# A change to a kernel

A Trainium2 kernel in raw Bass. Each change is traced through the code before it is run; then its result is given, and at the end why.

## The inputs

From the reference program:

~~~python
D_MODEL = 1024
BATCH = 1
SEQ = 256
DEPTH = 1
NORM_EPS = 1e-6
N_BRANCHES = 4
BRANCH_WIDTH = 512
D_FF = 4 * D_MODEL
Q_BLOCK = 128
DN_HEADS = 4
DN_HEAD_DIM = 128
DN_CONV = 4
DN_CHUNK = 64
MLA_HEADS = 4
MLA_Q_RANK = 256
MLA_KV_RANK = 128
MLA_NOPE = 128
MLA_ROPE = 64
MLA_V = 128
MLA_QK_DIM = MLA_NOPE + MLA_ROPE
ROPE_THETA = 10000.0
SG_GROUPS = 4
SG_GROUP_DIM = 128
SG_CHUNK = 128
FOX_HEADS = 4
FOX_HEAD_DIM = 128
IN_SPLITS = (
    3 * DN_HEADS * DN_HEAD_DIM,
    DN_HEADS * DN_HEAD_DIM,
    DN_HEADS,
    DN_HEADS,
    MLA_Q_RANK,
    MLA_KV_RANK,
    MLA_ROPE,
    SG_GROUPS * SG_GROUP_DIM,
    SG_GROUPS * SG_GROUP_DIM,
    3 * FOX_HEADS * FOX_HEAD_DIM,
    FOX_HEADS,
    N_BRANCHES * D_MODEL,
)
D_IN = sum(IN_SPLITS)
DEPTH_2 = 2
PLE_DIM = 256
N_EVEN = (DEPTH_2 + 1) // 2
N_ODD = DEPTH_2 // 2
SSD_HEADS = 16
SSD_HEAD_DIM = 64
SSD_INNER = SSD_HEADS * SSD_HEAD_DIM
SSD_GROUPS = 2
SSD_HPG = SSD_HEADS // SSD_GROUPS
SSD_STATE = 128
def setup_inputs(seed=0):
    out = dict(first_inputs(seed))
    for name, value in second_inputs(seed + 1).items():
        if name != "x":
            out[name + "_2"] = value
    return out
def setup_inputs(seed=0):
    import zlib
    import numpy as np
    out = dict(_drawn_inputs(seed))
    spreads = {}
    factors = {'mla_q_norm_g': 5.233,
     'mla_kv_norm_g': 3.37,
     'mla_qk_q_g': 5.053,
     'mla_qk_k_g': 5.242,
     'fox_q_norm_g': 4.035,
     'fox_k_norm_g': 4.323,
     'ssd_conv_b_2': 8.0,
     'ssd_d_2': 47.886,
     'ssd_norm_w_2': 200.0,
     'b_qkv_2': 8.0,
     'attn_sinks_2': 8.0,
     'b_o_2': 5.099,
     'b_ple_gate_2': 8.0,
     'dn_a_log': 32.6,
     'sg_v_norm_g': 3.476,
     'dn_dt_bias': 8.0,
     'dn_out_norm_g': 3.189}
    for name, (base, spread) in spreads.items():
        noise = np.random.default_rng([zlib.crc32(name.encode()), seed]).standard_normal(out[name].shape)
        drawn = base * np.exp(spread * noise) if base else spread * noise
        out[name] = jnp.asarray(drawn.astype(out[name].dtype))
    for name, factor in factors.items():
        out[name] = (out[name] * factor).astype(out[name].dtype)
    return out
~~~

## The kernel

This version passes the check below. Parts that the changes do not touch are left out, as marked.

~~~python
from contextlib import ExitStack
import numpy as np
import concourse.bass as bass
from concourse import mybir
F32 = mybir.dt.float32
F32R = mybir.dt.float32r
I32 = mybir.dt.int32
ACT = mybir.ActivationFunctionType
ALU = mybir.AluOpType
AX_X = mybir.AxisListType.X
P = 128
TOK = 256
# ... lines 13 to 27 left out
SSD_H, SSD_D, SSD_N, SSD_G = 16, 64, 128, 2
# ... lines 29 to 179 left out
def build(nc, a, out):
    chunks, units = gemm_plan()
    turns = turn_plan()
# ... lines 183 to 187 left out
    with ctx:
# ... lines 189 to 197 left out
        XThi, XTlo = XT[:, 0], XT[:, 1]
# ... lines 199 to 218 left out
        ones = con("ones")
# ... lines 220 to 247 left out
        nlf = sb("nlf", [P, NT, 4], where=m1)
        ea = sb("ea", [P, 4], where=m1)
        gcs = sb("gcs", [P, 4, 4], where=m1)
        gex = sb("gex", [P, 3, NT, 4], where=m1)
# ... lines 252 to 359 left out
        still = dn[:, 11, 0:W // 2].bitcast(mybir.dt.bfloat16)
# ... lines 361 to 364 left out
        acc = ctx.enter_context(nc.psum_tensor("acc", [P, 2, NT, BANK], F32))
        pm = ctx.enter_context(nc.psum_tensor("pm", [P, 4, BANK], F32))
        def d_sq(j):
            return pm[:, 2 * j:2 * j + 2, :].rearrange("p a b -> p (a b)")
# ... lines 369 to 380 stand in the diff
        def evac_at(name):
            return evac[chunks[name][0] % 2], chunks[name][6]
        arrived, per_slot = [], [0] * RAW
        for u, (w, k, nk, c0, width) in enumerate(units):
# ... lines 385 to 439 left out
        def _(sp_):
# ... lines 441 to 458 left out
            sp_.wait_ge(S["x_end"], 3)
            sp_.dma_start(rows_out[:, :, 0:W], X[:, :, 0:W]).then_inc(S["out_done"], 16)
            for j, (t, at, n) in enumerate(((0, W, W), (1, W, HW), (1, W + HW, HW))):
                sp_.wait_ge(S["x_end"], 4 + j)
                sp_.dma_start(rows_out[:, t, at:at + n], X[:, t, at:at + n]).then_inc(S["out_done"], 16)
            sp_.wait_ge(S["out_done"], 64)
        @block.gpsimd
        def _(pool):
            nc.gpsimd.memset(still[:], 1.0).then_inc(S["still"], 1)
            for u, (w, k, nk, c0, width) in enumerate(units):
                if u in (begun("fg1_4", 0), begun("fg1_5", 0)):
                    t = int(u == begun("fg1_5", 0))
                    pool.wait_ge(S["t_pe"], turns["x7"][0] + 4)
                    pool.wait_ge(S["ln_in"], 16 * 5 * 2)
                    nc.gpsimd.tensor_tensor(X[:, t, :], X[:, t, :], lnr[:, 1, :], ALU.add).then_inc(S["x7_b"], 1)
                pool.wait_ge(S["w_hi"], u + 1)
                nc.gpsimd.tensor_tensor(piece(wlo, u), piece(raw, u), piece(whi, u).bitcast(F32),
                                        ALU.subtract).then_inc(S["w_lo"], 1)
        @block.scalar
        def _(act):
            seq = [0]
            def link(ins):
                seq[0] += 1
                ins.then_inc(S["act_seq"], 1)
                act.wait_ge(S["act_seq"], seq[0])
            def fn(out_, in_, func, **k):
                return nc.scalar.activation(out_, in_, func, **k)
            def logs():
                nc.scalar.preload_act_table_set("natural_log_exp_and_others")
            split = [0]
            def high_halves(until):
                while split[0] < min(until, len(units)):
                    u = split[0]
# ... lines 492 to 496 left out
                    split[0] += 1
            def ready(name):
                high_halves(landed(name) + AHEAD)
                act.wait_ge(S["w_used"], landed(name))
            def leave(name, out_, func=ACT.Copy):
                ready(name)
                view = accF(name) if chunks[name][5] == "F" else accT(name)
                fn(out_, view, func).then_inc(evac_at(name)[0], 1)
            def turn(name, hi, gain=None, first=0, stop=None):
                g0, n, nf = turns[name]
                for g in range(first, n if stop is None else stop):
# ... lines 508 to 510 left out
                    if gain is None:
                        fn(hi[:, 2 * g:2 * g + k, :], bank, ACT.Copy).then_inc(S["t_hi"], 1)
                    else:
                        for f in range(k):
                            last = fn(hi[:, 2 * g + f, :], bank[:, f, :], ACT.Copy, scale=gain(2 * g + f))
                        last.then_inc(S["t_hi"], 1)
            def turn_half(name, hi, t, h, bias=None):
                g = turns[name][0] + 2 * t + h
                act.wait_ge(S["t_pe"], g + 1)
                bank = pm[:, g % 4, :].rearrange("p (f t) -> p f t", t=P)
                if bias is None:
                    last = fn(hi[:, 4 * h:4 * h + 4, t * P:(t + 1) * P], bank, ACT.Copy)
# ... lines 523 to 528 stand in the diff
                turn_half(name, hi, t, 1)
            def rstd(out_, in_, n, eps, k=1):
                link(fn(out_, in_, ACT.Ln, scale=1.0 / n, bias=eps))
                return fn(out_, out_, ACT.Exp, scale=-0.5)
            act.dma_start(ct[:, 0:HEAD_COLS], a["consts"][:, 0:HEAD_COLS]).then_inc(S["id_in"], 16)
# ... lines 534 to 558 left out
            fn(onesR[:], ones, ACT.Copy)
# ... lines 560 to 569 left out
            ready("abc")
            act.wait_ge(S["sp_in"], 1)
            act.wait_ge(S["c_in"], 48)
            fn(ea[:], headv("dn_a_log"), ACT.Exp)
            fn(sp_y[:, :, 0:8], sp_y[:, :, 0:8], ACT.Exp, scale=-1.0)
            fn(beta[:], accT("abc")[:, :, 4:8], ACT.Exp, scale=-1.0).then_inc(S["sp_e"], 1)
            nc.scalar.preload_act_table_set("natural_log")
            act.wait_ge(S["dn_l2"], 1)
            sums = pm[:].rearrange("p a b -> p (a b)")
            link(fn(sums, sums, ACT.Ln, bias=eps6))
            logs()
            fn(sums, sums, ACT.Exp, scale=-0.5).then_inc(S["dn_rn"], 1)
            act.wait_ge(S["dn_g"], 1)
            fn(abc[:], accT("abc")[:, :, 0:ABC], ACT.Copy).then_inc(evac_at("abc")[0], 1)
            link(silu(2))
# ... lines 585 to 592 stand in the diff
                fn(by_tile(d_br[diag(j)]), own(2, j), ACT.Copy)
            act.wait_ge(S["dn_e0"], 1)
            fn(d_e, d_e, ACT.Exp).then_inc(S["dn_e"], 1)
            fn(d_egr, pm[:, 0:2, :].rearrange("p a b -> p (a b)"), ACT.Exp).then_inc(S["dn_egr"], 1)
            leave("fq", fx[:, :, 0:W])
# ... lines 598 to 610 left out
            fn(rs1[:, 0:16], rs1[:, 0:16], ACT.Exp, scale=-0.5).then_inc(S["f_rn"], 1)
# ... lines 612 to 627 left out
            fn(rs1[:, 16:28], rs1[:, 16:28], ACT.Exp, scale=-0.5).then_inc(S["s_rn"], 1)
# ... lines 629 to 648 left out
            act.wait_ge(S["t_lo"], turns["oa"][0] + turns["oa"][1])
# ... lines 650 to 774 left out
            fn(sp_y[:], sp_y[:], ACT.Exp, scale=-1.0).then_inc(S["dt_e"], 1)
# ... lines 776 to 785 left out
            fn(eac[:], acs[:, 1:3, :], ACT.Exp).then_inc(S["s_eac"], 1)
# ... lines 787 to 798 left out
            for hb in range(8):
                act.wait_ge(S["b_e0"], hb + 1)
                row = pm[:, row_bank(hb), :]
                fn(row, row, ACT.Exp).then_inc(S["b_e"], 1)
# ... lines 803 to 818 left out
            def load_rows(i):
                for j, n in enumerate(("ln_mix_g", "ln_mix_b", "ln_ffn_g", "ln_ffn_b", "b_ple_gate")):
                    act.dma_start(lnr[:, j, :], a[f"{n}{i}"].partition_broadcast(P)).then_inc(S["ln_in"], 16)
            act.wait_ge(S["t_lo"], turns["y"][0] + turns["y"][1])
# ... lines 823 to 825 left out
            def layer_norm(n, t):
                act.wait_ge(S["ln_sum"], 2 * n + t + 1)
                rstd(rs[:, t:t + 1], moments[:, t, 1:2], 1, eps5).then_inc(S["ln_rs"], 1)
            def centre(t):
                for c in range(2):
                    x = pm[:, (turns["x7"][0] + 2 * t + c) % 4, :]
                    fn(x, x, ACT.Identity, scale=-1.0, bias=moments[:, t, 0:1]).then_inc(S["x7_c"], 1)
            def feed_forward(i):
# ... lines 834 to 859 left out
                for c in range(DFF2 // HW):
                    k = DFF2 // HW * i + c
                    high_halves(landed(f"fg{i}_{c}") + AHEAD)
                    act.wait_ge(*evac_at(f"fg{i}_{c}"))
                    fn(sg[:], sg[:], ACT.Silu).then_inc(S["h_g"], 1)
                    high_halves(landed(f"fu{i}_{c}") + AHEAD)
                    act.wait_ge(S["h_x"], k + 1)
                    fn(Hhi[:, 2 * c:2 * c + 2, :], hm, ACT.Copy).then_inc(S["h_hi"], 1)
# ... lines 868 to 878 left out
                def sigmoid(part, view):
                    act.wait_ge(S["g_x"], 2 * i + part + 1)
                    fn(view, view, ACT.Sigmoid).then_inc(S["g_s"], 1)
# ... lines 882 to 894 left out
            act.dma_start(bv[:], a["b_v"].partition_broadcast(P)).then_inc(S["q_in"], 16)
            act.dma_start(bo[:], a["b_o"].partition_broadcast(P)).then_inc(S["q_in"], 16)
# ... lines 897 to 911 left out
            key_copy(0).then_inc(S["a_kd"], 1)
# ... lines 913 to 916 left out
            key_copy(3).then_inc(S["a_kd"], 1)
# ... lines 918 to 943 left out
        def _(v):
            seq = [0]
            V = nc.vector
            def link(ins):
                seq[0] += 1
                ins.then_inc(S["dve_seq"], 1)
                v.wait_ge(S["dve_seq"], seq[0])
            def turn(name, hi, lo, gain=None, first=0, stop=None):
                g0, n, nf = turns[name]
                for g in range(first, n if stop is None else stop):
                    k = min(2, nf - 2 * g)
                    v.wait_ge(S["t_hi"], g0 + g + 1)
                    bank = pm[:, (g0 + g) % 4, 0:k * TOK].rearrange("p (f t) -> p f t", t=TOK)
                    if gain is None:
                        V.tensor_tensor(lo[:, 2 * g:2 * g + k, :], bank, hi[:, 2 * g:2 * g + k, :].bitcast(F32),
                                        ALU.subtract).then_inc(S["t_lo"], 1)
                    else:
                        for f in range(k):
                            last = V.scalar_tensor_tensor(
                                out=lo[:, 2 * g + f, :], in0=bank[:, f, :], scalar=gain(2 * g + f),
                                in1=hi[:, 2 * g + f, :].bitcast(F32), op0=ALU.mult, op1=ALU.subtract)
                        last.then_inc(S["t_lo"], 1)
            def turn_half(name, hi, lo, t, h, bias=None):
                g = turns[name][0] + 2 * t + h
                bank = pm[:, g % 4, :].rearrange("p (f t) -> p f t", t=P)
                part = slice(4 * h, 4 * h + 4), slice(t * P, (t + 1) * P)
                if bias is None:
                    v.wait_ge(S["t_hi"], g + 1)
# ... lines 972 to 983 stand in the diff
            def variance(out_, sums, n, eps):
                return V.tensor_scalar(out_, sums, 1.0 / n, eps, ALU.mult, ALU.add)
            def refine(out_, r, x, y):
                link(V.tensor_tensor(y, x, r, ALU.mult))
                link(V.scalar_tensor_tensor(out=y, in0=y, scalar=-0.5, in1=r, op0=ALU.mult, op1=ALU.mult))
                return V.scalar_tensor_tensor(out=out_, in0=y, scalar=1.5, in1=r, op0=ALU.add, op1=ALU.mult)
            def half_variance(first, n, sums, count, eps, sign=1.0):
                return V.tensor_scalar(rv[:, first:first + n], sums, -0.5 * sign / count, -0.5 * sign * eps, ALU.mult, ALU.add)
# ... lines 992 to 1025 left out
            sums, z = acc[:, 1, 1, 0:NT], acc[:, 1, 1, NT:2 * NT]
            link(V.tensor_scalar(sums, ss[:, 0:NT], -0.5 / D, -0.5e-6, ALU.mult, ALU.add))
            for t in range(NT):
                last = V.tensor_scalar(z[:, t:t + 1], sums[:, t:t + 1], rs[:, t:t + 1], rs[:, t:t + 1], ALU.mult, ALU.mult)
# ... lines 1030 to 1034 left out
            v.wait_ge(S["t_lo"], turns["x0"][0] + 4)
# ... lines 1036 to 1073 left out
            for j, name in enumerate(("dq", "dk", "dv")):
# ... lines 1075 to 1094 left out
                else:
                    v.wait_ge(S["dn_sqh"], j)
                    V.tensor_tensor(head_part(BRlo, j - 1), d_sq(j - 1), head_part(BRhi, j - 1).bitcast(F32),
                                    ALU.subtract).then_inc(S["dn_sql"], 1)
# ... lines 1099 to 1102 left out
            link(V.scalar_tensor_tensor(out=gf, in0=gf, scalar=-1.0,
                                        in1=headv("fox_f_bias").unsqueeze(1).to_broadcast([P, NT, 4]),
                                        op0=ALU.mult, op1=ALU.subtract))
# ... lines 1106 to 1111 left out
            last.then_inc(S["sp_in"], 1)
            v.wait_ge(S["sp_e"], 1)
            free = acc[:, chunks["abc"][0] % 2, 0, ABC + DN_H + 4:BANK]
            softplus = softplus_tail(logit[:, :, 0:8], sp_y[:, :, 0:8], 8, free, 0, 16)
            V.tensor_copy(nlf[:], softplus[:, :, 4:8])
            link(V.scalar_tensor_tensor(out=dng[:], in0=softplus[:, :, 0:4], scalar=-1.0,
                                        in1=ea[:].unsqueeze(1).to_broadcast([P, NT, 4]), op0=ALU.mult, op1=ALU.mult))
            plus = free[:, 0:NT * 4].rearrange("p (t h) -> p t h", t=NT)
            link(V.tensor_scalar(plus, beta[:], 1.0, None, ALU.add))
            V.reciprocal(beta[:], plus).then_inc(S["dn_g"], 1)
            v.wait_ge(S["dn_rn"], 1)
            V.scalar_tensor_tensor(out=qT, in0=pm[:, 0:2, :].rearrange("p a b -> p (a b)"), scalar=DH ** -0.5,
# ... lines 1124 to 1134 stand in the diff
                    i = h * NT + t
                    for j in range(2):
# ... lines 1137 to 1143 stand in the diff
            for i in range(2):
                last = V.scalar_tensor_tensor(out=pm[:, i, :], in0=d_e, scalar=1.0, in1=pm[:, i, :],
                                              op0=ALU.min, op1=ALU.mult)
            last.then_inc(S["dn_lt"], 1)
            v.wait_ge(S["dn_lt"], 1)
            v.wait_ge(S["dn_egr"], 1)
            V.tensor_tensor(d_lt, pm[:, 0, :], d_br, ALU.mult)
            V.tensor_tensor(by_tile(d_at), by_tile(pm[:, 1, :]), con("tri64c").unsqueeze(1).to_broadcast([P, 8, 64]),
                            ALU.mult).then_inc(S["dn_lt"], 1)
            v.wait_ge(S["dn_lt"], 2)
# ... lines 1154 to 1156 left out
            V.tensor_tensor(by_tile(d_y), con("identc").unsqueeze(1).to_broadcast([P, 8, 64]), by_tile(d_t1),
                            ALU.subtract).then_inc(S["dn_y1"], 1)
            v.wait_ge(S["dn_kv"], 1)
            kp = ht(pm[:, 0:2, :].rearrange("p a b -> p (a b)"))
            vp = ht(pm[:, 2:4, :].rearrange("p a b -> p (a b)"))
            V.tensor_tensor(ht(d_kbe), kp, heads_of(gex[:, 2]), ALU.mult)
            V.tensor_tensor(ht(d_kdec), kp, heads_of(gex[:, 1]), ALU.mult)
# ... lines 1164 to 1179 left out
            for s in range(1, 6):
# ... lines 1181 to 1186 left out
                if s < 5:
                    q, x = two_banks(1, d_x)
                    V.tensor_tensor(x, x, q, ALU.subtract).then_inc(S["dn_xn"], 1)
# ... lines 1190 to 1289 left out
            V.tensor_tensor(BRlo[:, branch_tiles(2), :].rearrange("p a b -> p (a b)"), spatial,
                            BRhi[:, branch_tiles(2), :].rearrange("p a b -> p (a b)").bitcast(F32),
                            ALU.subtract).then_inc(S["s_lo"], 1)
# ... lines 1293 to 1343 left out
            def output_low1(st):
                v.wait_ge(S["a_hi"], st + 1)
                V.tensor_tensor(heads_tiles(BRlo, st), pm[:, 2 * (st % 2), :], heads_tiles(BRhi, st).bitcast(F32),
                                ALU.subtract).then_inc(S["a_lo"], 1)
# ... lines 1348 to 1375 left out
            for c in range(DFF // HW):
# ... lines 1377 to 1387 left out
                V.tensor_tensor(FFlo[:, 2 * c:2 * c + 2, :], f1s, FFhi[:, 2 * c:2 * c + 2, :].bitcast(F32),
                                ALU.subtract).then_inc(S["f1_lo"], 1)
# ... lines 1390 to 1446 left out
            sums = pm[:, 3, 2 * P:2 * P + 3 * SSD_H].rearrange("p (k h) -> p k h", k=3)
            link(V.tensor_copy(acs[:, 0:2, :], sums[:, 0:2, :]))
            V.tensor_tensor(acs[:, 2, :], sums[:, 2, :], acs[:, 0, :], ALU.subtract).then_inc(S["s_acc"], 1)
# ... lines 1450 to 1550 left out
            def first_half(n, at, turned, t):
                v.wait_ge(S["ln_sum"], 2 * n + t + 1)
                link(half_variance(t, 1, moments[:, t, 1:2], 1, 1e-5))
                v.wait_ge(S["ln_in"], 16 * 5 * (n // 2 + 1))
                link(centred(n, at, turned, t, 0))
                v.wait_ge(S["ln_rs"], 2 * n + t + 1)
                refine_columns(t, 1)
                scaled(at, turned, t, 0)
            def layer_norm(n, at, products, turned):
                for c, name in enumerate(products):
# ... lines 1561 to 1567 left out
                    else:
                        v.wait_ge(S["t_half"], n + 1)
# ... lines 1570 to 1597 left out
            def feed_forward(i):
                for c in range(DFF2 // HW):
                    k = DFF2 // HW * i + c
                    v.wait_ge(S["w_used"], landed(f"fg{i}_{c}"))
                    if k:
                        v.wait_ge(S["h_x"], k)
                    link(V.tensor_copy(sg[:], accB(f"fg{i}_{c}", 1)))
                    V.tensor_tensor(sg[:], accB(f"fg{i}_{c}", 0), sg[:], ALU.add)\
                        .then_inc(evac_at(f"fg{i}_{c}")[0], 1)
                    v.wait_ge(S["w_used"], landed(f"fu{i}_{c}"))
                    if k:
                        v.wait_ge(S["h_lo"], k)
# ... lines 1610 to 1613 left out
                    v.wait_ge(S["h_g"], k + 1)
                    V.tensor_tensor(hm, hm, sg[:], ALU.mult).then_inc(S["h_x"], 1)
                    v.wait_ge(S["h_hi"], k + 1)
                    V.tensor_tensor(Hlo[:, 2 * c:2 * c + 2, :], hm, Hhi[:, 2 * c:2 * c + 2, :].bitcast(F32),
                                    ALU.subtract).then_inc(S["h_lo"], 1)
                if i == 1:
                    v.wait_ge(S["x7_b"], 2)
                layer_norm(2 * i + 1, 2, (f"fd{i}_0", f"fd{i}_1"), ("x5", "x8")[i])
                def gate(part, c):
# ... lines 1623 to 1625 left out
                    V.tensor_tensor(gate, gate, lnr[:, 4, cols].unsqueeze(1).to_broadcast([P, NT, W]), ALU.add)\
                        .then_inc(S["g_x"], 1)
                    v.wait_ge(S["g_s"], 2 * i + part + 1)
# ... lines 1629 to 1631 left out
                    last.then_inc(S["x_end"], 1)
                    v.wait_ge(S["x_end"], 2 * i + part + 1)
                    V.engine_nop().then_inc(evac_at(name)[0], 1)
                def gate_piece(j):
                    t, at, n = ((0, W, W), (1, W, HW), (1, W + HW, HW))[j]
                    gate, cols = last_gate(j), slice(at, at + n)
                    V.tensor_tensor(gate, gate, lnr[:, 4, cols], ALU.add).then_inc(S["g_x"], 1)
                    v.wait_ge(S["g_s"], 4 + j)
                    v.wait_ge(*evac_at("pw1_1"))
                    link(V.tensor_tensor(gate, gate, pwt[:, 1, t, at - W:at - W + n], ALU.mult))
                    V.tensor_tensor(X[:, t, cols], gate, X[:, t, cols], ALU.add).then_inc(S["x_end"], 1)
# ... lines 1643 to 1648 left out
                else:
                    v.wait_ge(S["t_half"], 5)
                    gate_piece(0)
                    v.wait_ge(S["t_half"], 6)
# ... lines 1653 to 1678 left out
            def output_low(st):
                v.wait_ge(S["a_o"], st + 5)
                link(V.tensor_copy(AThi[:, st, :], pm[:, 2 * (st % 2), 0:TOK]))
                V.tensor_tensor(ATlo[:, st, :], pm[:, 2 * (st % 2), 0:TOK], AThi[:, st, :].bitcast(F32),
                                ALU.subtract).then_inc(S["a_lo"], 1)
# ... lines 1684 to 1687 left out
            v.wait_ge(S["q_in"], 32)
# ... lines 1689 to 1700 left out
            def layer_norm_by_tile():
                def moments_of(t):
                    summed(2, "x7", t)
                    v.wait_ge(S["ln_sum"], 2 * 2 + t + 1)
                    link(half_variance(t, 1, moments[:, t, 1:2], 1, 1e-5, -1.0))
                def root(t):
                    v.wait_ge(S["ln_rs"], 2 * 2 + t + 1)
                    refine_columns(t, 1, -1.0)
                def unbiased(t, c):
                    cols = slice(c * W, (c + 1) * W)
                    v.wait_ge(S["x7_c"], 2 * t + c + 1)
                    V.scalar_tensor_tensor(out=X[:, t, cols], in0=staged("x7", t, c), scalar=rs[:, t:t + 1],
                                           in1=lnr[:, 0, cols], op0=ALU.mult, op1=ALU.mult).then_inc(S["xh"], 1)
                def bias(f):
                    return bcol("ln_mix_b", f)
                v.wait_ge(S["x7_t"], 1)
                residual(2, "ao0c", "x7", 0, 0).then_inc(S["x7_f"], 1)
                v.wait_ge(S["x7_f"], 1)
                V.bn_stats(stats[:, 0, 0, :], staged("x7", 0, 0))
                v.wait_ge(S["t_half"], 3)
                residual(2, "ao1c", "x7", 1, 0).then_inc(S["x7_f"], 1)
                v.wait_ge(S["x7_f"], 2)
# ... lines 1723 to 1726 left out
                v.wait_ge(S["ln_in"], 16 * 5 * 2)
# ... lines 1728 to 1745 left out
        def _(pe):
# ... lines 1747 to 1758 left out
            def turn_half(name, n, t, h):
                g = turns[name][0] + 2 * t + h
                pe.wait_ge(S["xh"], 4 * n + 2 * t + h + 1)
# ... lines 1762 to 1768 left out
            def turned(name):
                return lambda j: (S["t_lo"], turns[name][0] + j + 1)
# ... lines 1771 to 1786 left out
            def tiles_apart(name, hi, lo, half, between={}, apart=APART, ready=None):
# ... lines 1788 to 1790 left out
                for t in range(NT):
                    for u in range(end - apart, end):
                        if (t, u - end + apart) in between:
                            between[t, u - end + apart]()
                        if ready is not None:
                            pe.wait_ge(*ready(t, u - first))
# ... lines 1797 to 1801 left out
                    if t == 0 and half:
                        last.then_inc(S["t_half"], 1)
            def units_B(name, us, ready):
                n, first, _, kt, width, _, _ = chunks[name]
                for u in us:
                    pe.wait_ge(S["w_hi"], u + 1)
                    for i in range(units[u][2]):
                        k = 2 * UK * (u - first) + i
                        if ready is not None and i % UK == 0:
                            pe.wait_ge(*ready(k // UK))
# ... lines 1812 to 1824 left out
            def product(name, hi, lo, start=0, stop=None, ready=None, used=1):
                n, first, end, kt, width, mode, left = chunks[name]
                begins, ends = name not in CONTINUED, name not in PARTIAL
                if start == 0:
                    enter(name)
                us = range(first + start, end if stop is None else first + stop)
                if mode == "B":
                    last = units_B(name, us, ready)
                    if used:
                        last.then_inc(S["w_used"], used)
                    return
                for u in us:
                    pe.wait_ge(S["w_lo"], u + 1)
                    for i in range(units[u][2]):
                        k = STEP[mode] * (u - first) + i
                        if ready is not None and i % UK == 0:
                            pe.wait_ge(*ready(k // UK))
                        wh, wl = piece(whi, u)[:, i, :], piece(wlo, u)[:, i, :]
                        done, opens = ends and k == kt - 1, begins and k == 0
                        if mode == "T":
                            for t in range(NT):
                                tok = slice(t * P, (t + 1) * P)
                                o = acc[:, n % 2, t, 0:width]
                                T.matmul(o, hi[:, k, tok], wh, start=opens, stop=False)
                                T.matmul(o, hi[:, k, tok], wl, start=False, stop=False)
                                last = T.matmul(o, lo[:, k, tok], wh, start=False, stop=done)
                        else:
                            for f in range(width // P):
                                o = acc[:, n % 2, f // 2, (f % 2) * TOK:(f % 2 + 1) * TOK]
                                fs = slice(f * P, (f + 1) * P)
                                T.matmul(o, wh[:, fs], hi[:, k, :], start=opens and f % 2 == 0, stop=False,
                                         skip_group_check=True)
                                T.matmul(o, wh[:, fs], lo[:, k, :], start=False, stop=False, skip_group_check=True)
                                last = T.matmul(o, wl[:, fs], hi[:, k, :], start=False, stop=done,
                                                skip_group_check=True)
                    if used:
                        last.then_inc(S["w_used"], used)
            def mm(o, lhs, rhs, start=True, stop=True, **k):
                return T.matmul(o, lhs, rhs, start=start, stop=stop, **k)
# ... lines 1864 to 1870 left out
            pe.wait_ge(S["still"], 1)
# ... lines 1872 to 1898 left out
            def high_part(j):
                pe.wait_ge(S["w_hi"], first_dq + j + 1)
                pe.wait_ge(S["t_hi"], turns["x0"][0] + j + 1)
                raw_part(whi, BRhi, j, starts=j == 0)
                pe.wait_ge(S["t_lo"], turns["x0"][0] + j + 1)
# ... lines 1904 to 1926 left out
            product("dk", XThi, XTlo, 0, 3, ready=turned("x1"))
# ... lines 1928 to 1938 left out
            for i in range(4):
                tiles = slice(2 * i, 2 * i + 2)
                mm(pm[:, i, :], onesR[:], BRhi[:, tiles, :].rearrange("p f t -> p (f t)"), stop=False)
                last = mm(pm[:, i, :], onesR[:], BRlo[:, tiles, :].rearrange("p f t -> p (f t)"), start=False)
            last.then_inc(S["dn_l2"], 1)
            from_x("z")
            pe.wait_ge(S["dn_qkn"], 1)
            pe.wait_ge(S["dn_g"], 1)
            both = [ap.rearrange("p t h -> p (t h)") for ap in (dng[:], nlf[:])]
# ... lines 1948 to 1956 stand in the diff
                    row_of(flat(i), gcs[:, t, h:h + 1])
                    last = row_of(flat(2 * BANK + i), beta[:, t, h:h + 1])
            last.then_inc(S["dn_rows"], 1)
            from_x("fq", 2, 4)
            from_x("fk", 0, 1)
            pe.wait_ge(S["dn_qkn"], 1)
            pe.wait_ge(S["dn_e0"], 1)
            pe.wait_ge(S["dn_egr"], 1)
            for h in range(4):
                for t in range(NT):
                    i = (h * NT + t) * P
                    for j in range(2):
                        at, cols = i // 2, slice(i + 64 * j, i + 64 * j + 64)
                        mm(pm[diag(j), 0, at:at + 64], kT[:, cols], kT[:, cols])
                        last = mm(pm[diag(j), 1, at:at + 64], kT[:, cols], qT[:, cols])
            last.then_inc(S["dn_kk"], 1)
            from_x("fk", 1, 3)
            pe.wait_ge(S["dn_lt"], 2)
# ... lines 1975 to 1977 left out
            last.then_inc(S["dn_kv"], 1)
# ... lines 1979 to 1981 left out
            def half(name, hi, lo, u, i, used=1):
# ... lines 1983 to 1989 left out
                if mode == "F":
                    for f in range(width // P):
                        o = acc[:, n % 2, f // 2, (f % 2) * TOK:(f % 2 + 1) * TOK]
                        fs = slice(f * P, (f + 1) * P)
                        T.matmul(o, wh[:, fs], hi[:, k, :], start=k == 0 and f % 2 == 0, stop=False,
                                 skip_group_check=True)
                        T.matmul(o, wh[:, fs], lo[:, k, :], start=False, stop=False, skip_group_check=True)
                        last = T.matmul(o, wl[:, fs], hi[:, k, :], start=False, stop=k == kt - 1,
                                        skip_group_check=True)
# ... lines 1999 to 2091 left out
            def score1(st):
# ... lines 2093 to 2096 left out
                if st < 2:
                    def wide(first):
                        for t in range(NT):
                            for j in range(2):
                                h, n = 2 * st + j, P * (t + 1)
                                last = mm(scores(st)[:, j, P * t:P * t + n], mT[:, h, t * P:(t + 1) * P],
                                          mT[:, 4 + h, 0:n], start=first and t == 0, stop=not first,
                                          skip_group_check=True)
                        return last
                    def rotary(first):
                        for t in range(NT):
                            for j in range(2):
                                r, n = slice(ROPE * j, ROPE * (j + 1)), P * (t + 1)
                                last = mm(scores(st)[:, j, P * t:P * t + n], mR[r, st, t * P:(t + 1) * P],
                                          mR[r, 2 + st, 0:n], start=first and t == 0, stop=not first,
                                          skip_group_check=True)
# ... lines 2113 to 2274 left out
            mm(pm[:, 3, 2 * P + 2 * SSD_H:2 * P + 3 * SSD_H], ones, da[:, 0, :]).then_inc(S["s_ac"], 1)
# ... lines 2276 to 2295 left out
            def heads_out(hb):
# ... lines 2297 to 2300 left out
                for r in range(4):
                    at = (4 * half + r) * SSD_D
                    x = (b % 2) * W + at
                    last = mm(pm[:, 2, at:at + SSD_D], em[:, hb % 4, r, :], xdt[:, b // 2, x:x + SSD_D])
# ... lines 2305 to 2324 left out
            def from_short(name, start=0, stop=None):
                product(name, BYhi[:, KD:], BYlo[:, KD:], start, stop, ready=lambda j: (S["c_lo"], j // 2 + 1))
# ... lines 2327 to 2331 left out
            product("mo0b", BYhi[:, 0:KD], BYlo[:, 0:KD], ready=turned("y"))
            tiles_apart("mo1b", BYhi[:, 0:KD], BYlo[:, 0:KD], True)
            def feed_forward(i):
                a_turn, b_turn = (("x4", "x5"), ("x7", "x8"))[i]
                def p_turned(t, j):
                    return turned(("p0", "p1")[i])(0)
                if i == 0:
                    tiles_apart(f"pw{i}_0", PThi, PTlo, False, {(1, 0): lambda: turn_tile(a_turn, 2 * i, 0)}, 1, p_turned)
                    tiles_apart(f"pw{i}_1", PThi, PTlo, False, {(1, 0): lambda: turn_half(a_turn, 2 * i, 1, 0)}, 1, p_turned)
# ... lines 2341 to 2347 stand in the diff
                tiles_apart(f"fd{i}_1", Hhi, Hlo, True, {(1, APART): lambda: turn_tile(b_turn, 2 * i + 1, 0)},
                            APART + 1)
                def second_tile():
                    turn_half(b_turn, 2 * i + 1, 1, 0)
                    ahead = f"pg{i}_1"
# ... lines 2353 to 2355 left out
                tiles_apart(f"pg{i}_0", XThi, XTlo, False,
                            {(1, 0): second_tile, (1, 1): lambda: turn_half(b_turn, 2 * i + 1, 1, 1)},
                            ready=lambda t, j: turned(b_turn)(2 * t + j // 2))
# ... lines 2359 to 2361 left out
            pe.wait_ge(S["x_end"], 1)
            turn("x6", X, stop=2)
            product("pg0_1", XThi, XTlo, 3)
            product("aq0a", XThi[:, 0:4], XTlo[:, 0:4], ready=turned("x6"))
            product("aka", XThi[:, 0:4], XTlo[:, 0:4], 0, 1)
            pe.wait_ge(S["x_end"], 2)
            turn("x6", X, first=2)
            product("aka", XThi[:, 0:4], XTlo[:, 0:4], 1)
            product("aq0", XThi[:, 4:8], XTlo[:, 4:8], ready=lambda j: turned("x6")(2 + j))
# ... lines 2371 to 2373 left out
            def score(st):
                if st >= 2:
                    pe.wait_ge(S["a_lo"], st + 3)
                if st == 2:
                    pe.wait_ge(S["a_kd"], 2)
# ... lines 2379 to 2381 left out
                for j in range(2):
                    r = slice(64 * j, 64 * j + 64)
                    keys = akr[r, kv // 2, :] if kv % 2 == j else akd[r, kv, :]
                    mm(scores_sinks(st)[:, j, 1:P + 1], aqT[r, st, 0:P], keys[:, 0:P])
                    last = mm(scores_sinks(st)[:, j, P + 1:3 * P + 1], aqT[r, st, P:TOK], keys)
# ... lines 2387 to 2443 left out
            pe.wait_ge(S["a_kd"], 1)
# ... lines 2445 to 2476 left out
            last_rows(0, 1, 0).then_inc(S["x7_t"], 1)
            last_rows(1, 1, 0).then_inc(S["t_half"], 1)
# ... lines 2479 to 2484 left out
            pe.wait_ge(S["x7_f"], 1)
# ... lines 2486 to 2490 left out
            pe.wait_ge(S["x7_f"], 2)
# ... lines 2492 to 2494 left out
            def stay_warm(count):
                for _ in range(count):
                    T.matmul(acc[:, chunks["fg1_0"][0] % 2, 0, :], onesR[:],
                             AThi[:, 0:2, :].rearrange("p k t -> p (k t)"), start=True, stop=True)
# ... lines 2499 to 2509 stand in the diff
                pe.wait_ge(S["w_lo"], u + 1)
                last = unit_T("pg1_1", u, XThi, XTlo, 0)
            last.then_inc(S["t_half"], 1)
            for h in range(2):
                if h == 1:
# ... lines 2515 to 2524 left out
                if h == 0:
                    last.then_inc(S["t_half"], 1)
# ... lines 2527 to 2566 left out
~~~

## The check

Each version is built for the chip and then run in the instruction-level simulator with its race detector on. The run must end, and the outputs must be finite and agree with the reference within bounds. A version can fail by a data race, a semaphore race, a deadlock, NaN or inf, wrong values, a read of memory that it has not written, or a refusal by the build. The simulator fills memory that was never written with NaN and refuses most reads of bytes that still belong to an earlier tile.

## Change 1, to the kernel above

~~~diff
--- before.py
+++ after.py
@@ -369,12 +369,12 @@
         def head_part(t, j):
             return t[:, 4 * j:4 * j + 4, :].rearrange("p f t -> p (f t)")
         names = """p0_in f_rows x_in x1_in id_in r_in c_in k_in w_hi w_lo w_used evac0 evac1 t_pe t_hi t_lo rstd rs_col rs_row rs_sb g_in g_col cols dn_sqh dn_sql
-            still dn_l2 dn_rn dn_qkn sp_in sp_e dn_g dn_gc dn_gcs dn_gex dn_rows dn_e0 dn_egr dn_e dn_kk dn_lt dn_kv
+            still dn_l2 dn_rn dn_qkn sp_in sp_e dn_g dn_sums dn_rows dn_e0 dn_egr dn_e dn_kk dn_lt dn_kv
             dn_vb dn_y1 dn_ml dn_xn dn_t1 dn_t1c dn_pq dn_y dn_uw dn_uws sc_ws sc_vn sc_su sc_s dn_osq dn_oss dn_orn dn_o
             m_cn m_cn2 m_in m_sqs m_ss m_rn m_ang m_cs m_rope m_tn m_tnc m_tr m_trc a_sc a_s a_e a_p a_pt a_ptc
             a_o a_hi a_lo f_sq f_ss f_rn f_xn f_t f_tc f_d s_sq s_ss s_rn s_v s_w s_wt s_mx s_m s_hi s_lo f1_hi f1_lo silu2 p_in dt_in dt_e dt_done s_cb s_xs s_xd s_bt s_btc s_ac
             s_acc s_eac s_xe s_st s_stc s_yo s_yod b_row b_e0 b_e b_m b_y b_yd y_ss y_n c_out c_hi c_lo
-            ln_in ln_sum ln_rs xh h_x h_g h_hi h_lo a_kd g_x g_s x_end t_half x7_t x7_f x7_c x7_b q_in act_seq dve_seq out_done""".split()
+            ln_in ln_sum ln_rs xh h_x h_g h_hi h_lo a_kd g_x g_s x_end t_half x7_t x7_f x7_q x7_l x7_c x7_b q_in act_seq dve_seq out_done""".split()
         S = {n: sem(n) for n in names}
         s_raw = [sem(f"s_raw{i}") for i in range(RAW)]
         evac = (S["evac0"], S["evac1"])
@@ -523,6 +523,8 @@
                 else:
                     for f in range(4):
                         last = fn(hi[:, 4 * h + f, t * P:(t + 1) * P], bank[:, f, :], ACT.Identity, bias=bias(4 * h + f))
+                        if (t, h, f) == (1, 0, 1):
+                            last.then_inc(S["x7_q"], 1)
                 last.then_inc(S["t_hi"], 1)
             def turn_tile(name, hi, t):
                 turn_half(name, hi, t, 0)
@@ -585,8 +587,8 @@
             leave("z", zs[:], ACT.Silu)
             high_halves(begun("fq", 2) + AHEAD)
             logs()
-            act.wait_ge(S["dn_gcs"], 1)
-            fn(gex[:, 0:2, :, :], gcs[:].rearrange("p (k t) h -> p k t h", k=2), ACT.Exp).then_inc(S["dn_gex"], 1)
+            act.wait_ge(S["dn_sums"], 2)
+            fn(gex[:, 0:2, :, :], gcs[:].rearrange("p (k t) h -> p k t h", k=2), ACT.Exp).then_inc(S["dn_sums"], 1)
             act.wait_ge(S["dn_rows"], 1)
             act.wait_ge(S["dn_qkn"], 1)
             for j in range(2):
@@ -972,12 +974,18 @@
                     last = V.tensor_tensor(lo[:, part[0], part[1]], bank, hi[:, part[0], part[1]].bitcast(F32),
                                            ALU.subtract)
                 else:
-                    v.wait_ge(S["t_hi"], turns[name][0] + 2 * h + t + 1)
+                    early = (t, h) == (1, 0)
+                    if early:
+                        v.wait_ge(S["x7_q"], 1)
                     for f in range(4):
+                        if f == (2 if early else 0):
+                            v.wait_ge(S["t_hi"], turns[name][0] + 2 * h + t + 1)
                         last = V.scalar_tensor_tensor(out=lo[:, 4 * h + f, part[1]], in0=bank[:, f, :],
                                                       scalar=bias(4 * h + f),
                                                       in1=hi[:, 4 * h + f, part[1]].bitcast(F32),
                                                       op0=ALU.add, op1=ALU.subtract)
+                        if early and f == 1:
+                            last.then_inc(S["x7_l"], 1)
                 last.then_inc(S["t_lo"], 1)
             def scratch(bank, n, at=0):
                 return pm[:, bank, at:at + n]
@@ -1124,11 +1132,11 @@
                                    in1=qT, op0=ALU.mult, op1=ALU.mult)
             V.tensor_tensor(kT, pm[:, 2:4, :].rearrange("p a b -> p (a b)"), kT, ALU.mult).then_inc(S["dn_qkn"], 1)
             v.wait_ge(S["dn_qkn"], 1)
-            v.wait_ge(S["dn_gc"], 1)
+            v.wait_ge(S["dn_sums"], 1)
             sums = pm[:, 0, 0:16].rearrange("p (k h) -> p k h", h=4)
             V.tensor_copy(ncs[:], pm[:, 0, 16:24].rearrange("p (t h) -> p t h", t=NT))
             link(V.tensor_copy(gcs[:, 0:2, :], sums[:, 0:2, :]))
-            V.tensor_tensor(gcs[:, 2:4, :], sums[:, 2:4, :], gcs[:, 0:2, :], ALU.subtract).then_inc(S["dn_gcs"], 1)
+            V.tensor_tensor(gcs[:, 2:4, :], sums[:, 2:4, :], gcs[:, 0:2, :], ALU.subtract).then_inc(S["dn_sums"], 1)
             v.wait_ge(S["dn_rows"], 1)
             for h in range(4):
                 for t in range(NT):
@@ -1137,7 +1145,7 @@
                         last = V.tensor_scalar(d_e[diag(j), 64 * i:64 * i + 64], own(0, j)[:, i, :],
                                                gcs[diag(j), t, h:h + 1], 0.0, ALU.subtract, ALU.min)
             last.then_inc(S["dn_e0"], 1)
-            v.wait_ge(S["dn_gex"], 1)
+            v.wait_ge(S["dn_sums"], 3)
             V.tensor_tensor(gex[:, 2], beta[:], gex[:, 0], ALU.mult)
             v.wait_ge(S["dn_kk"], 1)
             v.wait_ge(S["dn_e"], 1)
@@ -1948,9 +1956,9 @@
             mm(pm[:, 0, 0:8], con("tri64"), both[0])
             mm(pm[:, 0, 8:16], con("blk64"), both[0])
             mm(pm[:, 0, 16:24], con("tri"), both[1])
-            mm(pm[:, 0, 20:24], ones, nlf[:, 0, :], start=False, skip_group_check=True).then_inc(S["dn_gc"], 1)
+            mm(pm[:, 0, 20:24], ones, nlf[:, 0, :], start=False, skip_group_check=True).then_inc(S["dn_sums"], 1)
             from_x("fq", 0, 2)
-            pe.wait_ge(S["dn_gcs"], 1)
+            pe.wait_ge(S["dn_sums"], 2)
             for h in range(4):
                 for t in range(NT):
                     i = (h * NT + t) * P
@@ -2341,7 +2349,8 @@
                     turn_half(a_turn, 2 * i, 1, 1)
                 n = DFF2 // HW
                 for c in range(n):
-                    product(f"fg{i}_{c}", XThi, XTlo, ready=None if c else lambda j: turned(a_turn)(1 + 2 * (j // 2)))
+                    product(f"fg{i}_{c}", XThi, XTlo, ready=None if c else (
+                        lambda j: (S["x7_l"], 1) if i and j == 0 else turned(a_turn)(1 + 2 * (j // 2))))
                     product(f"fu{i}_{c}", XThi, XTlo)
                 product(f"fd{i}_0", Hhi, Hlo, ready=lambda j: (S["h_lo"], n * i + j + 1))
                 product(f"fd{i}_1", Hhi, Hlo, 0, KF2 // UK - APART - 1)
@@ -2499,11 +2508,10 @@
             enter("fg1_0")
             stay_warm(2)
             turn_half("x7", 2, 0, 1)
-            stay_warm(2)
             turn_half("x7", 2, 1, 0)
-            stay_warm(2)
+            stay_warm(1)
             turn_half("x7", 2, 1, 1)
-            stay_warm(6)
+            stay_warm(4)
             feed_forward(1)
             n, first, end, kt, width, _, _ = chunks["pg1_1"]
             for u in range(first + 1, end):
~~~

### Trace

1. The hunks, in order.
- Names: `dn_gc`, `dn_gcs`, `dn_gex` give way to `dn_sums`; `x7_q`, `x7_l` are added. The semaphore count is unchanged.
- ScalarE `turn_half`, bias branch: an increment of `x7_q` after the activation at (t, h, f) = (1, 0, 1).
- ScalarE: the Exp into `gex[:, 0:2]` waits for `dn_sums` >= 2 and increments `dn_sums`.
- VectorE `turn_half`, bias branch: for (t, h) = (1, 0), f = 0, 1 wait on `x7_q` only; the `t_hi` wait moves before f = 2; `x7_l` is incremented at f = 1. Touches `pm[:, g % 4, :]`, `hi`, `lo`.
- VectorE: waits `dn_sums` >= 1, increments `dn_sums` on the `gcs[:, 2:4]` subtract.
- VectorE: waits `dn_sums` >= 3 before `gex[:, 2]`.
- TensorE: the last sums matmul increments `dn_sums`; TensorE waits `dn_sums` >= 2.
- TensorE `feed_forward`: `fg1_0` waits on `x7_l` >= 1 for j = 0.
- TensorE: `stay_warm` counts 2, 2, 2, 6 become 2, 0, 1, 4.

2. The merged semaphore `dn_sums`. Can a wait be met by the wrong increment? The three increments run by hand:
- TensorE `mm(pm[:, 0, 20:24], ones, nlf[:, 0, :], ...)` gives 1. It depends on no earlier `dn_sums` value.
- VectorE passes `v.wait_ge(S["dn_sums"], 1)`, copies, and its subtract into `gcs[:, 2:4, :]` gives 2.
- ScalarE passes `act.wait_ge(S["dn_sums"], 2)`, and its Exp gives 3.
Each increment sits behind a wait for the value before it. Value 1 can come only from TensorE, 2 only from VectorE, 3 only from ScalarE. TensorE's wait for 2 always includes VectorE's increment, and VectorE's wait for 3 includes the Exp. No printed line uses the old names after the change. This merge preserves every edge.

3. The new increments. `x7_q` hangs on the activation at f = 1, while `t_hi` hangs on f = 3, so no instruction carries two. `x7_l` hangs on f = 1 and `t_lo` on f = 3 in the same way. The bias branch with `bias(f)` returning `bcol("ln_mix_b", f)` belongs to `layer_norm_by_tile`, the turn "x7". The call sites are left out; the printed lines show one definition for this purpose, so one increment of each is expected.

4. ScalarE on the half (1, 0). With g0 = `turns["x7"][0]`, g = g0 + 2·1 + 0 = g0 + 2, and `bank = pm[:, g % 4, :]` viewed as `"p (f t) -> p f t", t=P`. With `pm` of shape [P, 4, BANK] in fp32 and four pieces of 128 columns, the view is 512 fp32, one 2 KiB bank. After `act.wait_ge(S["t_pe"], g + 1)` ScalarE runs:
- f = 0: reads columns 0:128, writes `hi[:, 0, 128:256]`.
- f = 1: reads columns 128:256, writes `hi[:, 1, 128:256]`, increments `x7_q`.
- f = 2: reads columns 256:384.
- f = 3: reads columns 384:512, increments `t_hi`.
All four reads cover 128 partitions of the same bank. No wait stands between f = 1 and f = 2.

5. VectorE on the same half. It computes the same `g` and the same `bank`. With `early` true it passes `v.wait_ge(S["x7_q"], 1)` and runs:
- f = 0: `in0=bank[:, 0, :]`, columns 0:128, `in1=hi[:, 0, 128:256]`.
- f = 1: columns 128:256, `in1=hi[:, 1, 128:256]`, increments `x7_l`.
- f = 2: first `v.wait_ge(S["t_hi"], g0 + 2·0 + 1 + 1)`, that is g0 + 2.
- f = 3: columns 384:512, increments `t_lo`.
The SBUF side: `hi[:, 1]` is covered by `x7_q` directly. `hi[:, 0]` is written by the activation just before on a queue that the Trainium skill, "PSUM — Partial Sum Buffer", calls strict FIFO, which speaks of issue; the `t_hi` increment on the last of four activations relied on the same chain before. This is a lesser question than the bank.

6. The bank. Does anything keep VectorE's f = 0, 1 reads apart from ScalarE's f = 2, 3 reads? ScalarE waits on nothing from VectorE inside the loop. VectorE's only wait before f = 0 is `x7_q`, raised on completion of ScalarE's f = 1, which is the moment at which ScalarE proceeds to f = 2 and f = 3. Before the change the wait on `t_hi` held all four VectorE reads until ScalarE had finished the bank. Now two engines read one bank, on all four quadrants, at disjoint columns, with no order either way. The same skill page states that any two of TensorE, ScalarE and VectorE on one bank and quadrant collide, a ScalarE read against a VectorE read included, and that disjoint columns do not help. An earlier VectorE wait could hide the overlap only if it implied `t_hi` >= g0 + 2 already; the lines before the call are left out, and no printed wait does so. This is a PSUM bank conflict.

7. TensorE's `ready` for `fg1_0`. For i = 1, c = 0, j = 0 the wait is `x7_l` >= 1, formerly `t_lo` >= g0 + 2. From the VectorE index 2h + t + 1, the order of halves is (0,0), (1,0), (0,1), (1,1), so g0 + 2 stood for both tiles of h = 0, features 0 to 3. `x7_l` covers features 0 and 1 of tile 1, with tile 0 earlier on the VectorE queue. For j = 1 the wait is `turned(a_turn)(1)`, `t_lo` >= g0 + 2, covering features 2 and 3; j = 2 and 3 wait for g0 + 4. The old formula `1 + 2 * (j // 2)` gives two j per four features, so one j spans two k tiles, which agrees with `x7_l`. For i = 0 the lambda falls to the old wait. `UK` itself is left out. The step holds on the printed arithmetic.

8. Deadlock. ScalarE's `x7_q` needs only `t_pe` >= g0 + 3, raised by TensorE's `turn_half("x7", 2, 1, 0)`, which precedes `feed_forward(1)`. VectorE's `x7_l` follows `x7_q`. TensorE waits for it afterwards. No cycle appears.

9. `stay_warm`. Its body is matmuls into `acc[:, ..., 0, :]` with `start=True, stop=True`, without waits or increments. Fewer of them remove no ordering, and the product that follows opens its own accumulation group.

10. Weighing. The `dn_sums` merge, the `x7_l` wait and the shorter warm-up close on printed lines. The fault that remains is step 6: VectorE's reads of columns 0:256 and ScalarE's reads of columns 256:512 of `pm[:, (g0 + 2) % 4, :]` are unordered on every schedule. The doubt is whether the detector counts read against read at disjoint columns; the check names PSUM bank conflicts among data races. The forecast is a data race by bank conflict in the "x7" turn.

Verdict before the run: it fails with a data race (chance of passing: 22 in 100).

### Result

The version failed with a data race.

~~~text
PsumBankConflict: PSUM bank conflict (core 0): DVE READ(pm) and the earlier Activation READ(pm) both use PSUM bank 4, partitions 0-31, and nothing orders them: the earlier instruction is Activation instruction #697 and engine DVE is only synchronized with Activation instructions through #695.
Prior Instruction I-3359 : ACT Activation out=[dt.float32r@XT_set+896:[[4096, 128], [1, 128]]] in=[dt.float32@pm_set+384:[[2048, 128], [1, 128]], dt.float32@colB_set+105:[[110, 128], [1, 1]], 1, 0] func=ActivationFunctionType.Identity  update:S[t_hi]++1
Current Instruction I-5081 : DVE TensorScalarPtr wait:S[x7_q]>=1 out=[dt.float32r@XT_set+2176:[[4096, 128], [1, 128]]] in=[dt.float32@pm_set:[[2048, 128], [1, 128]], dt.float32@colB_set+102:[[110, 128], [1, 1]], dt.float32@XT_set+128:[[4096, 128], [1, 128]]] op0=AluOpType.add reverse0=False op1=AluOpType.subtract reverse1=False apply_transpose=False is_tensor_scalar_addr=False is_scalar_tensor_tensor=True is_tensor_tensor_scan=False negate_second_output=False 
~~~

## Trying a fix

Step 6 found it: Activation #697, from `pm_set+384` with update `t_hi`, is ScalarE's f = 3; I-5081, from `pm_set` after `x7_q`, is VectorE's f = 0. Both use PSUM bank 4. ScalarE's f = 2 must wait for `x7_l`.

~~~diff
--- before.py
+++ after.py
@@ -526,4 +526,5 @@
                         if (t, h, f) == (1, 0, 1):
                             last.then_inc(S["x7_q"], 1)
+                            act.wait_ge(S["x7_l"], 1)
                 last.then_inc(S["t_hi"], 1)
             def turn_tile(name, hi, t):
~~~

The bank passes from ScalarE's f = 0, 1 by `x7_q` to VectorE's, back by `x7_l`, then on by `t_hi`; `x7_l` still releases `fg1_0` early. The new risk is a deadlock, if VectorE first needs a later ScalarE instruction. The message shows VectorE synchronized only through #695, which by count is f = 1, so that is unlikely. A hidden fault in the early product or the shorter warm-up remains possible. Chance of passing: 88 in 100.

The patched version passed the check.

The run confirms that VectorE's and ScalarE's reads of the bank are now ordered and that the feared deadlock did not arise; it was not run on a chip. The patch cures the fault and keeps `x7_l`, giving up the overlap of ScalarE's f = 2, 3 with VectorE's f = 0, 1. "must wait" is too strong: VectorE's old `t_hi` wait before f = 0 would order them too. No run tested `dn_sums` alone.

## Why change 1 failed

The deciding rule is from the Trainium skill, "PSUM — Partial Sum Buffer": two engines on one bank and quadrant collide, read against read and at disjoint columns included. By that page a chip would be harmed too when the reads overlap, with `PSUM_COLLISION` and mostly wrong data for the readers; not run on a chip. Before the change, VectorE's `t_hi` wait before all four reads protected them.

The trace in hindsight. Step 6 decided it: "two engines read one bank, on all four quadrants, at disjoint columns, with no order either way". One clause of step 10 is false: the printed check lists a data race but does not name PSUM bank conflicts; only the result classes this conflict as a data race. The message settles the doubt of step 10: read against read at disjoint columns counts. It also shows that no left-out wait implied `t_hi`, which step 6 had left open. Step 3 rested on left-out call sites, step 7 on the left-out `UK` and an inferred order of halves, so "close on printed lines" in step 10 is too strong for the `x7_l` wait. One clause of step 6 is too strong as well: no wait makes ScalarE hold f = 2 until f = 1 completes, so that completion need not be the moment at which it proceeds. The verdict does not rest on it. The patched version keeps `dn_sums`, the `x7_l` wait of `fg1_0` and the shorter warm-up, and its pass agrees with steps 2, 7, 8 and 9. The trace named no second fault, and the patched run showed none.

To carry over. When a wait is moved or weakened so that one engine may touch PSUM sooner, check whether another engine can still have reads or writes under way or to come in the same bank and quadrant. Disjoint columns and read-only access do not make the overlap safe.
